# A change to a kernel

A Trainium2 kernel in Tile for eight cores. Each change is traced through the code before it is run; then its result is given, and at the end why.

## The inputs

From the reference program:

~~~python
D_MODEL = 1024
BATCH = 1
SEQ = 512
DEPTH = 1
CHUNK = 64
MIX_WIDTH = D_MODEL
ATTN_WIDTH = MIX_WIDTH // 2
ATTN_HEAD_DIM = 64
ATTN_HEADS = ATTN_WIDTH // ATTN_HEAD_DIM
ATTN_KV_HEADS = max(1, ATTN_HEADS // 4)
ATTN_GROUP = ATTN_HEADS // ATTN_KV_HEADS
WINDOW = 128
WIN_CHUNKS = WINDOW // CHUNK
DN_WIDTH = MIX_WIDTH - ATTN_WIDTH
DN_HEAD_DIM = 128
DN_HEADS = DN_WIDTH // DN_HEAD_DIM
DN_CONV_WIDTH = 4
N_EXPERTS = 32
TOP_K = 4
D_FF = D_MODEL
SWIGLU_LIMIT = 7.0
SWIGLU_ALPHA = 1.702
MOE_BLOCK = 128
NORM_EPS = 1e-6
IN_SIZES = (ATTN_HEADS * ATTN_HEAD_DIM, ATTN_KV_HEADS * ATTN_HEAD_DIM, ATTN_KV_HEADS * ATTN_HEAD_DIM,
            DN_WIDTH, DN_WIDTH, DN_WIDTH, DN_WIDTH, DN_HEADS, DN_HEADS)
IN_WIDTH = sum(IN_SIZES)
IN_SPLITS = tuple(int(s) for s in np.cumsum(IN_SIZES)[:-1])
kernel_name = "hybrid_swa_sink_gdn_moe_block"
~~~

The reference program's inputs, by name, type and shape, before any split over the cores:

~~~text
x: bfloat16 [1, 512, 1024]
norm_mix_w: bfloat16 [1, 1024]
w_in: bfloat16 [1, 1024, 2824]
attn_q_norm_w: bfloat16 [1, 64]
attn_k_norm_w: bfloat16 [1, 64]
attn_sinks: bfloat16 [1, 8]
dn_conv_w: bfloat16 [1, 4, 1536]
dn_a_log: bfloat16 [1, 4]
dn_dt_bias: bfloat16 [1, 4]
dn_out_norm_w: bfloat16 [1, 128]
w_out: bfloat16 [1, 1024, 1024]
norm_ffn_w: bfloat16 [1, 1024]
router_w: bfloat16 [1, 1024, 32]
router_b: bfloat16 [1, 32]
expert_w_gate_up: bfloat16 [1, 32, 1024, 2048]
expert_b_gate_up: bfloat16 [1, 32, 2048]
expert_w_down: bfloat16 [1, 32, 1024, 1024]
expert_b_down: bfloat16 [1, 32, 1024]
~~~

## The kernel

This version passes the check below. Parts that the changes do not touch are left out, as marked.

~~~python
from concourse import mybir, bass
BF = mybir.dt.bfloat16
F = mybir.dt.float32
I32 = mybir.dt.int32
A = mybir.AluOpType
AF = mybir.ActivationFunctionType
X = mybir.AxisListType.X
E8 = ("core_a", "core_b", "hbm")
RG = [list(range(8))]
EPS = 1e-6
C = 128
def input_shard_spec():
# ... lines 13 to 17 left out
class Arena:
    def __init__(self, pool, limit):
        self.pool, self.limit, self.held, self.names = pool, limit, [], {}
    def __call__(self, name, shape, dtype, s, e):
# ... lines 22 to 27 left out
        self.place(name, size, s, e)
        return self.pool.tile(shape, dtype, name=name, tag=name, offset=self.names[name])
    def place(self, name, size, s, e):
        off = 0
        for o, z, s2, e2 in sorted(self.held):
            if s2 <= e and s <= e2 and o < off + size and off < o + z:
                off = o + z
        assert off + size <= self.limit, (name, off, size, [(q, sum(h[1] for h in self.held if h[2] <= q <= h[3])) for q in range(s, e + 1)])
        self.held.append((off, size, s, e))
        self.names[name] = off
def kernel(tc, ins, outs):
    nc = tc.nc
    V, S, G, T, P = nc.vector, nc.scalar, nc.gpsimd, nc.tensor, nc.sync
    out = outs[0]
    sp = nc.sync.partition_id()
    ap_ = nc.scalar.partition_id()
    vp = nc.vector.partition_id()
    S.preload_act_table_set("natural_log_exp_and_others")
    E = mybir.EngineType
    SYNC = mybir.DependencyInfo(mybir.DependencyClass.Sync, mybir.DependencyReason.DATA)
    def merge(gens, until=None):
        while gens:
            for g in list(gens):
                try:
                    next(g)
                except StopIteration:
                    gens.remove(g)
                    if g is until:
                        return
    with tc.sbuf_pool(name="sb", bufs=1) as pool, tc.psum_pool(name="pp", bufs=8) as pp:
        al = Arena(pool, 207 * 1024)
        def ps(dt=F):
            return pp.tile([128, 512] if dt == F else [128, 1024], dt, name="ps", tag="ps")
        spans = [(0, 60)] * 3 + [(0, 52)] * 3 + [(40, 60)] * 3
        for e in range(3):
# ... lines 63 to 68 stand in the diff
        Wp = al("Wp", [128, 8, 648], BF, 0, 19)
        wlo = al("wlo", [128, 8, 128], BF, 0, 19)
        wo = al("wo", [128, 8, 1024], BF, 0, 35)
        wmix = al("wmix", [128, 8], BF, 0, 10)
        wqk2 = al("wqk2", [64, 2], BF, 0, 29)
        sinks = al("sinks", [128, 1], BF, 0, 29)
        cw = al("cw", [4, 384], BF, 0, 10)
        par = al("par", [128, 2], BF, 0, 10)
        onw = al("onw", [128, 64], BF, 0, 29)
        wffn = al("wffn", [64, 1024], BF, 0, 39)
# ... lines 79 to 82 left out
        bcol = al("bcol", [128, 8, 8], BF, 0, 39)
        xo = al("xo", [64, 1024], BF, 0, 39)
        for t in range(4):
            P.dma_start(out=x_sb[:, t, :], in_=x[0, 128 * t : 128 * (t + 1), :])
        wv = ins["w_in"][0].rearrange("(p k) n -> p k n", k=8)
        cwv = ins["dn_conv_w"][0]
# ... lines 89 to 104 stand in the diff
        P.dma_start(out=W[:, :, 392:520], in_=wv[:, :, bass.ds(hd * 128 + 768, 128)])
        P.dma_start(out=W[:, :, 520:584], in_=wv[:, :, bass.ds(hd * 128 + hf * 64 + 1792, 64)])
        P.dma_start(out=W[:, :, 584:648], in_=wv[:, :, bass.ds(hd * 128 + (1 - hf) * 64 + 1792, 64)])
        P.dma_start(out=W[:, :, 0:64], in_=wv[:, :, bass.ds(sp * 64, 64)])
        P.dma_start(out=W[:, :, 64:128], in_=wv[:, :, bass.ds((sp // 4) * 64 + 512, 64)])
# ... lines 110 to 115 stand in the diff
        P.dma_start(out=wr[:], in_=ins["router_w"][0].rearrange("(p k) n -> p k n", k=8))
        P.dma_start(out=wffk[:], in_=ins["norm_ffn_w"][0].rearrange("(p k) -> p k", k=8))
        P.dma_start(out=wffn[:], in_=ins["norm_ffn_w"][0].partition_broadcast(64))
        P.dma_start(out=rb[:], in_=ins["router_b"][0].partition_broadcast(64))
        P.dma_start(out=xo[:], in_=x[0, bass.ds(sp * 64, 64), :])
        P.dma_start(out=bdn[:], in_=ins["expert_b_down"][0])
        P.dma_start(out=bcol[:], in_=ins["expert_b_gate_up"][0].rearrange("e (a p m) -> p (e a) m", a=2, m=8))
        wgu_d, wd_d = ins["expert_w_gate_up"], ins["expert_w_down"]
        wt = {}
        def load_w(e, j, after=None):
            wt[e, j] = w = al("w%d%d" % (e % 3, j), [128, 8, 1024], BF, 0, 0)
            src = (
# ... lines 128 to 131 left out
            for q in range(2):
                d = P.dma_start(out=w[:, 4 * q : 4 * q + 4, :], in_=src[:, 4 * q : 4 * q + 4, :])
                if after is not None:
                    tc.add_manual_dep(d.ins, after.ins.name, SYNC)
# ... lines 136 to 138 left out
        identf = al("identf", [128, 128], F, 0, 60)
        identb = al("identb", [128, 128], BF, 0, 60)
        onesf = al("onesf", [128, 128], F, 0, 60)
# ... lines 142 to 148 stand in the diff
        mB = al("mB", [128, 4, 128], BF, 0, 29)
        sel4 = al("sel4", [4, 4, 128], BF, 0, 10)
        neg = al("neg", [1, 64], F, 0, 29)
        iota_i = al("iota_i", [128, C], I32, 0, 10)
        iota1 = al("iota1", [128, C], BF, 0, 60)
        V.memset(onesb[:], 1.0)
# ... lines 155 to 157 left out
        G.affine_select(out=identb[:], in_=onesb[:], pattern=[[-1, 128]], compare_op=A.is_equal, fill=0.0, base=0, channel_multiplier=1)
        V.memset(onesf[:], 1.0)
        G.affine_select(out=identf[:], in_=onesf[:], pattern=[[-1, 128]], compare_op=A.is_equal, fill=0.0, base=0, channel_multiplier=1)
        G.affine_select(out=sel4[:], in_=onesb[0:4, :].unsqueeze(1).to_broadcast([4, 4, 128]),
                        pattern=[[-1, 4], [0, 128]], compare_op=A.is_equal, fill=0.0, base=0, channel_multiplier=1)
        pads = [al("pad%d" % g, [128, 516], BF, 0, 19) for g in range(3)]
        for g in range(3):
            V.memset(pads[g][:, 0:3], 0.0)
        G.affine_select(out=trile[:], in_=onesf[:], pattern=[[1, 128]], compare_op=A.is_ge, fill=0.0, base=0, channel_multiplier=-1)
# ... lines 167 to 173 stand in the diff
                G.affine_select(out=b3, in_=o3, pattern=[[-n, 128 // n], [0, n]], compare_op=A.is_ge, fill=0.0, base=0, channel_multiplier=1)
                G.affine_select(out=b3, in_=b3, pattern=[[n, 128 // n], [0, n]], compare_op=A.is_ge, fill=0.0, base=n - 1, channel_multiplier=-1)
            G.iota(iota_i[:], pattern=[[1, C]], base=1, channel_multiplier=0)
            G.tensor_copy(iota1[:], iota_i[:])
            G.tensor_scalar(mB[:, 0, :], blk[:, 0, :], -1.0, None, A.mult)
            for i in (1, 2):
                G.tensor_tensor(mB[:, i, :], blk[:, i, :], blk[:, i - 1, :], A.subtract)
            G.tensor_tensor(mB[:, 3, :], onesb[:], blk[:, 2, :], A.subtract)
        def rsq(o, i, n):
            p = o.shape[0]
            S.activation(o, i, AF.Ln, scale=1.0 / n, bias=epst[0:p, :])
            S.activation(o, o, AF.Exp, scale=-0.5)
        def warm(n):
            pw_ = ps()
            for _ in range(n):
                T.matmul(pw_[:], lhsT=onesb[:], rhs=wz[:], start=True, stop=True)
        def fl(ap):
# ... lines 191 to 197 stand in the diff
        ss = al("ss", [128, 4], F, 0, 10)
        rs = al("rs", [128, 4], F, 0, 29)
        junk = al("junk", [128, 1024], BF, 0, 19)
        junk2 = al("junk2", [128, 1024], BF, 0, 10)
        par3 = al("par3", [128, 3], F, 0, 29)
        wmf = al("wmf", [128, 8], F, 0, 10)
        xk = x_sb[:].rearrange("p t (f k) -> p t k f", k=8)
        def wscale(eng, c0, c1):
            eng.tensor_tensor(Wp[:, :, c0:c1], W[:, :, c0:c1], wmix[:].unsqueeze(2).to_broadcast([128, 8, c1 - c0]), A.mult)
        pts = []
        for t in range(4):
            pt = ps(BF)
            pts.append(pt)
            for k in range(8):
                T.transpose(pt[:, 128 * k : 128 * (k + 1)], xk[:, t, k, :], identb[:])
# ... lines 213 to 219 stand in the diff
        ssq(0)
# ... lines 221 to 236 stand in the diff
                d = dst[:, 128 * t : 128 * (t + 1)]
                T.matmul(d, lhsT=cols[:, t : t + 1].to_broadcast([128, 128]), rhs=identf[:], start=True, stop=mask is None)
                if mask is not None:
                    T.matmul(d, lhsT=identb[:], rhs=mask[:], start=False, stop=True)
        diag = al("diag", [128, 3, 4, 128], BF, 0, 19)
        pcs = []
        for j in range(4):
            pc = ps()
            pcs.append(pc)
# ... lines 246 to 252 stand in the diff
        def proj(g):
            c0 = 264 + 128 * g
            pg = ps()
            pgs.append(pg)
            for k in range(8):
                T.matmul(pg[:], lhsT=Wp[:, k, c0 : c0 + 128], rhs=xT[:, k, :], start=(k == 0), stop=(k == 7))
# ... lines 259 to 266 left out
        def tokp(t):
            pt = ps()
            for k in range(8):
                lh = xT[:, k, 128 * t : 128 * (t + 1)]
                T.matmul(pt[:, 0:264], lhsT=lh, rhs=Wp[:, k, 0:264], start=(k == 0), stop=(k == 7), skip_group_check=True)
                if k < 7:
                    T.matmul(pt[:, 0:128], lhsT=lh, rhs=wlo[:, k, :], start=False, stop=False, skip_group_check=True)
                if k == 6:
                    lh7 = xT[:, 7, 128 * t : 128 * (t + 1)]
                    T.matmul(pt[:, 0:128], lhsT=lh7, rhs=wlo[:, 7, :], start=False, stop=False, skip_group_check=True)
            S.activation(tok[:, t, :], pt[:, 0:264], AF.Copy, scale=rs[:, t : t + 1])
        pr = ps()
        proj(0)
        rowbc(pr, rs)
        S.copy(Rb[:], pr[:])
# ... lines 282 to 287 stand in the diff
        pad_(1)
# ... lines 289 to 297 stand in the diff
        S.preload_act_table_set("natural_log_exp_and_others")
        sq = [al("sq%d" % i, [128, 512], BF, 10, 19) for i in range(2)]
        V.tensor_tensor(sq[0][:], kT[:], kT[:], A.mult)
        V.tensor_tensor(sq[1][:], qT[:], qT[:], A.mult)
        tokp(1)
        pss = ps()
        for i in range(2):
# ... lines 305 to 311 stand in the diff
        vtm = al("vtm", [128, 4, 128], BF, 10, 29)
        for t in range(4):
            tl = slice(128 * t, 128 * (t + 1))
            T.transpose(pk[:, tl], kT[:, tl], identb[:])
            T.transpose(pv[:, tl], vT[:, tl], identb[:])
        V.tensor_copy(fl(ktm[:]), pk[:, 0:512])
        V.tensor_copy(fl(vtm[:]), pv[:, 0:512])
        tokp(3)
        pkk, pqk = ps(), ps()
        dA = al("dA", [128, 512], F, 20, 29)
        dQ = al("dQ", [128, 512], F, 20, 29)
        Br = al("Br", [128, 4, 128], BF, 20, 29)
        Bl = al("Bl", [128, 3, 4, 128], BF, 20, 29)
        X0 = al("X0", [128, 4, 128], BF, 20, 29)
        intra = al("intra", [128, 4, 128], BF, 20, 29)
# ... lines 327 to 329 left out
        cwk, eq, ekend, egl, beta = (ecol[:, i, :] for i in range(5))
        kw = al("kw", [128, 4, 128], BF, 20, 29)
        ke = al("ke", [128, 4, 128], BF, 20, 29)
        vb = al("vb", [128, 4, 128], BF, 20, 29)
        vh = vp // 2
        def decay():
            for t in range(4):
                tl = slice(128 * t, 128 * (t + 1))
                T.matmul(pkk[:, tl], lhsT=kT[:, tl], rhs=kT[:, tl], start=True, stop=True)
                T.matmul(pqk[:, tl], lhsT=kT[:, tl], rhs=qT[:, tl], start=True, stop=True)
            y = al("y", [128, 2, 4], F, 10, 29)
            y1 = al("y1", [128, 2, 4], F, 10, 29)
            V.tensor_scalar(y[:, 0, :], tok[:, :, bass.ds(vh + 256, 1)].rearrange("p t o -> p (t o)"), -1.0, None, A.mult)
            V.tensor_scalar(y[:, 1, :], tok[:, :, bass.ds(vh + 260, 1)].rearrange("p t o -> p (t o)"), par3[:, 1:2], None, A.add)
            V.scalar_tensor_tensor(out=y1[:], in0=y[:], scalar=-1.0, in1=y[:], op0=A.mult, op1=A.min)
            S.activation(y1[:], y1[:], AF.Exp)
            S.activation(y1[:], y1[:], AF.Ln, bias=1.0)
            yield
            V.scalar_tensor_tensor(out=y1[:], in0=y[:], scalar=0.0, in1=y1[:], op0=A.max, op1=A.add)
            pG = ps()
            T.matmul(pG[:, 0:4], lhsT=trile[:], rhs=y1[:, 1, :], start=True, stop=True)
            T.matmul(pG[:, 4:8], lhsT=onesf[:], rhs=y1[:, 1, :], start=True, stop=True)
            tmp = al("tmp", [128, 3, 4], F, 10, 29)
            V.scalar_tensor_tensor(out=tmp[:, 0, :], in0=lnn[:, 0:4], scalar=-0.5, in1=y1[:, 0, :], op0=A.mult, op1=A.subtract)
            V.tensor_scalar(tmp[:, 1, :], lnn[:, 4:8], -0.5, -2.4260151319598084, A.mult, A.add)
            V.tensor_scalar(tmp[:, 2, :], lnn[:, 0:4], -0.5, None, A.mult)
            V.tensor_scalar(lnb, y1[:, 0, :], -1.0, None, A.mult)
            yield
            nA = par3[:, 2:3]
            V.scalar_tensor_tensor(out=rowA, in0=pG[:, 0:4], scalar=nA, in1=tmp[:, 0, :], op0=A.mult, op1=A.add)
            V.scalar_tensor_tensor(out=colS, in0=pG[:, 0:4], scalar=par3[:, 0:1], in1=tmp[:, 2, :], op0=A.mult, op1=A.add)
# ... lines 361 to 392 stand in the diff
        def mm2(p, lh, rh):
# ... lines 394 to 399 stand in the diff
                T.transpose(py[:, 128 * i : 128 * (i + 1)], xx[:, i, :], identb[:])
            yy = newt("Y0%d" % h)
            S.copy(fl(yy[:]), py[:, 0:256])
            yy = yy[:]
            yield
            for lv in range(3):
                bb = Bl[:, lv, 2 * h : 2 * h + 2, :]
                n1, nt = newt("n1%d" % h), newt("nt%d" % h)
                p1, p2 = ps(), ps()
                mm2(p2, bb, yy)
                mm2(p1, yy, bb)
                S.activation(fl(nt[:]), p2[:, 0:256], AF.Copy, scale=-1.0)
                V.tensor_copy(fl(n1[:]), p1[:, 0:256])
                yield
                qt, z = newt("qt%d" % h), newt("z%d" % h)
                p4, p3 = ps(), ps()
                mm2(p4, nt, xx)
                mm2(p3, n1, nt)
                V.tensor_tensor(fl(z[:]), p4[:, 0:256], fl(xx), A.add)
                S.activation(fl(qt[:]), p3[:, 0:256], AF.Copy, scale=-1.0)
                if lv < 2:
                    zt = newt("zt%d" % h)
                    p5 = ps()
                    mm2(p5, xx, nt)
                    V.tensor_tensor(fl(zt[:]), p5[:, 0:256], fl(yy), A.add)
                yield
                xn = newt("xn%d%d" % (lv, h))
                p6 = ps()
                mm2(p6, qt, z)
                V.tensor_tensor(fl(xn[:]), p6[:, 0:256], fl(z[:]), A.add)
                if lv < 2:
                    yn = newt("yn%d%d" % (lv, h))
                    p7 = ps()
                    mm2(p7, z, qt)
                    V.tensor_tensor(fl(yn[:]), p7[:, 0:256], fl(zt[:]), A.add)
                    yy = yn[:]
                xx = xn[:]
                yield
            cur[h] = xx
        cat = al("cat", [128, 4, 128], BF, 20, 29)
        gz = al("gz", [128, 4, 64], F, 10, 29)
        def attention():
# ... lines 442 to 467 left out
            for t in range(4):
                tl = slice(128 * t, 128 * (t + 1))
# ... lines 470 to 474 left out
            S.copy(ak[:], pkT[0:64, :])
            yield
            psc = ps()
            for t in range(4):
# ... lines 479 to 483 left out
                else:
                    T.matmul(psc[0:64, 64:128], lhsT=onesf[0:1, 0:64], rhs=neg[:], start=True, stop=True)
            yield
            am = al("am", [128, 4, 4], F, 20, 29)
            mx, nm, sm, es = am[:, 0, :], am[:, 1, :], am[:, 2, :], am[:, 3, :]
            V.tensor_reduce(mx, psc[:].rearrange("p (t k) -> p t k", t=4), axis=X, op=A.max)
            V.tensor_scalar(mx, mx, 0.125, snk[:], A.mult, A.max)
            V.tensor_scalar(nm, mx, -1.0, None, A.mult)
            yield
            Pb = al("Pb", [128, 4, 128], BF, 20, 29)
            for t in range(4):
                S.activation(Pb[:, t, :], psc[:, 128 * t : 128 * (t + 1)], AF.Exp, scale=0.125, bias=nm[:, t : t + 1], accum_out=sm[:, t : t + 1])
                if t == 1:
                    yield
            S.activation(es, nm, AF.Exp, bias=snk[:])
            yield
            V.tensor_add(sm, sm, es)
            V.reciprocal(sm, sm)
            pPT = ps(BF)
            for t in range(4):
                T.transpose(pPT[:, 128 * t : 128 * (t + 1)], Pb[:, t, :], identb[:])
            PT = al("PT", [128, 4, 128], BF, 20, 29)
            S.copy(fl(PT[:]), pPT[:, 0:512])
            yield
            pO = ps()
            for t in range(4):
                o1 = pO[64:128, 64 * t : 64 * t + 64]
                o0 = pO[0:64, 64 * t : 64 * t + 64]
                T.matmul(o1, lhsT=PT[:, t, 64:128], rhs=vA[:, t, :], start=True, stop=True)
# ... lines 513 to 535 stand in the diff
        junkb = al("junkb", [128, 512], BF, 20, 39)
        wn = []
# ... lines 538 to 548 left out
        S.activation(fl(wnn[:]), pw[:, 128:512], AF.Copy, scale=-1.0)
        usb = al("usb", [128, 3, 128], F, 20, 29)
        S.copy(fl(usb[:]), pu[:, 128:512])
        for t in range(4):
            tl = slice(128 * t, 128 * (t + 1))
            if t:
# ... lines 555 to 557 left out
                V.tensor_tensor(vn[:], pv_[:, 0:128], usb[:, t - 1, :], A.add)
            if t < 3:
                pS = ps()
                T.matmul(pS[:, 0:128], lhsT=ke[:, t, :], rhs=vn[:], start=True, stop=True)
# ... lines 562 to 564 left out
                else:
                    V.scalar_tensor_tensor(out=Sbn[:], in0=Sf[:], scalar=egl[:, t : t + 1], in1=pS[:, 0:128], op0=A.mult, op1=A.add)
                if t < 2:
                    Sfn = al("Sf%d" % t, [128, 128], F, 20, 29)
                    if t == 0:
                        S.copy(Sfn[:], pS[:, 0:128])
                    else:
                        V.scalar_tensor_tensor(out=Sfn[:], in0=Sf[:], scalar=egl[:, t : t + 1], in1=pS[:, 0:128], op0=A.mult, op1=A.add)
                    Sf = Sfn
            po = ps()
            T.matmul(po[:, 0:128], lhsT=intra[:, t, :], rhs=vn[:], start=True, stop=True)
            if t:
                T.matmul(po[:, 128:256], lhsT=qT[:, tl], rhs=Sb[:], start=True, stop=True)
                qs = al("qs%d" % t, [128, 128], F, 20, 29)
                S.activation(qs[:], po[:, 128:256], AF.Copy, scale=eq[:, t : t + 1])
                V.tensor_tensor(osb[:, t, :], po[:, 0:128], qs[:], A.add)
            else:
                S.copy(osb[:, t, :], po[:, 0:128])
# ... lines 583 to 585 left out
        snd = al("snd", [128, 8, 64], BF, 20, 29)
        rsq(orr[:], orr[:], 128)
        V.tensor_tensor(gz[:], osb[:, :, 0:64], gz[:], A.mult)
        V.tensor_tensor(cat[:, :, 64:128], gz[:], bc(orr[:], 64), A.mult)
        pt = ps(BF)
        for t in range(4):
            T.transpose(pt[:, 128 * t : 128 * (t + 1)], cat[:, t, :], identb[:])
# ... lines 593 to 611 stand in the diff
        V.memset(lg[:, 32:40], -3e38)
        pms = []
        for hh in range(2):
            sl = slice(512 * hh, 512 * hh + 512)
            pm = ps()
            for r in range(8):
                mm0 = T.matmul(pm[0:64, :], lhsT=rcv[:, r, :], rhs=wo[:, r, sl], start=(r == 0), stop=(r == 7))
                if hh == 0 and r == 0:
# ... lines 620 to 625 stand in the diff
        for k in range(8):
            T.transpose(pht[:, 64 * k : 64 * (k + 1)], hk[:, k, :], identf[0:64, 0:64])
        V.tensor_add(hss[:, 2:3], hss[:, 0:1], hss[:, 1:2])
        rs2 = hss[:, 2:3]
        rsq(rs2, rs2, 1024)
        hTf = hT[:].rearrange("p k f -> p (k f)")
        V.tensor_copy(hTf, pht[:])
# ... lines 633 to 646 stand in the diff
        S.activation(eg[:], lg[:, 0:32], AF.Exp, bias=gt[:, 0:1])
        V.memset(m8[:, 4:8], -3e38)
# ... lines 649 to 670 stand in the diff
        S.copy(gT[:], pgt[0:32, 0:64])
        S.preload_act_table_set("sigmoid_and_others")
        pbs = []
        for hh in range(2):
            sl = slice(512 * hh, 512 * hh + 512)
            pb = ps()
# ... lines 677 to 706 stand in the diff
                pz = ps()
                for i, e in enumerate(es_):
                    T.matmul(pz[:], lhsT=SgT[e][:, t, :], rhs=Y[e][:, 512 * hh : 512 * hh + 512], start=(i == 0), stop=(i == len(es_) - 1))
                dst(hh, t, pz)
        xes = {}
        def gather(e):
            xes[e] = xe = al("xe%d" % (e % 2), [128, 8, C], BF, 40, 60)
            for hh in range(2):
                px = ps()
                for k in range(4):
                    for t in range(4):
                        mm = T.matmul(px[:, C * k : C * (k + 1)], lhsT=hv[:, t, 4 * hh + k, :], rhs=S1[:, e, t, :], start=(t == 0), stop=(t == 3))
                (S.copy if hh else V.tensor_copy)(xe[:, 4 * hh : 4 * hh + 4, :].rearrange("p k c -> p (k c)"), px[:, 0 : 4 * C])
            return mm
        def d1(hh, t, pz):
            (S.copy if t % 2 else V.tensor_copy)(acc[:, t, hh, :], pz[:])
        def d2(hh, t, pz):
            V.tensor_tensor(part[hh][:, t, :], pz[:], acc[:, t, hh, :], A.add)
        g0 = gather(0)
# ... lines 726 to 731 stand in the diff
            wuv = wt[e, 1][:].rearrange("p k (f m) -> p k m f", m=8)
            wd = wt[e, 2]
            for j in range(2):
# ... lines 735 to 756 stand in the diff
            for t in range(4):
                T.transpose(pst[0:C, 128 * t : 128 * (t + 1)], Sg[:, e, t, :], identb[:])
            sgt = al("sgt%d" % e, [C, 4, 128], BF, 40, 60)
            S.copy(sgt[:].rearrange("p t c -> p (t c)"), pst[0:C, 0:512])
# ... lines 761 to 794 stand in the diff
~~~

## The check

Each version is built for the chip and then run in the instruction-level simulator with its race detector on. The run must end, and the outputs must be finite and agree with the reference within bounds. A version can fail by a data race, a semaphore race, a deadlock, NaN or inf, wrong values, a read of memory that it has not written, or a refusal by the build. The simulator fills memory that was never written with NaN and refuses most reads of bytes that still belong to an earlier tile. Tile gives a tile its slot at its first write; tiles of one tag take their slots in the order in which the code first writes them, while other ready work may be reordered; a deadlock over slots is found when the kernel is built.

## Change 1, to the kernel above

~~~diff
--- before.py
+++ after.py
@@ -63,6 +63,13 @@
             for j in range(3):
                 s0, e0 = spans[3 * e + j]
                 al.place("w%d%d" % (e, j), 16384, s0, e0)
+        for nm, kb, s0 in (
+            [("acc", 8, 40), ("S1", 4, 40), ("Sg", 4, 40)]
+            + [("y%d_" % e, 2, 50) for e in range(4)]
+            + [("sgt%d" % e, 1, 40) for e in range(4)]
+            + [("xe0", 2, 40), ("xe1", 2, 40), ("act0", 2, 50), ("act1", 2, 50), ("ga0", 2, 50), ("ga1", 2, 50), ("eex", 2, 50), ("up", 2, 50)]
+        ):
+            al.place(nm, kb * 1024, s0, 60)
         x = ins["x"]
         x_sb = al("x_sb", [128, 4, 1024], BF, 0, 10)
         W = al("W", [128, 8, 648], BF, 0, 10)
@@ -89,16 +96,10 @@
         S.dma_start(out=wmix[:], in_=ins["norm_mix_w"][0].rearrange("(p k) -> p k", k=8))
         hd = ap_ // 2
         hf = ap_ % 2
-        S.dma_start(out=par[:, 0:1], in_=ins["dn_a_log"][0, bass.ds(hd, 1)].partition_broadcast(128))
         S.dma_start(out=cw[:, 0:128], in_=cwv[:, bass.ds(hd * 128 + 512, 128)])
         S.dma_start(out=cw[:, 128:256], in_=cwv[:, bass.ds(hd * 128, 128)])
         S.dma_start(out=cw[:, 256:320], in_=cwv[:, bass.ds(hd * 128 + hf * 64 + 1024, 64)])
         S.dma_start(out=cw[:, 320:384], in_=cwv[:, bass.ds(hd * 128 + (1 - hf) * 64 + 1024, 64)])
-        S.dma_start(out=par[:, 1:2], in_=ins["dn_dt_bias"][0, bass.ds(hd, 1)].partition_broadcast(128))
-        S.dma_start(out=wqk2[:, 0:1], in_=ins["attn_q_norm_w"][0].unsqueeze(1))
-        S.dma_start(out=wqk2[:, 1:2], in_=ins["attn_k_norm_w"][0].unsqueeze(1))
-        S.dma_start(out=sinks[:], in_=ins["attn_sinks"][0, bass.ds(ap_, 1)].partition_broadcast(128))
-        S.dma_start(out=onw[:], in_=ins["dn_out_norm_w"][0, bass.ds(hf * 64, 64)].partition_broadcast(128))
         hd = sp // 2
         hf = sp % 2
         P.dma_start(out=W[:, :, 264:392], in_=wv[:, :, bass.ds(hd * 128 + 1280, 128)])
@@ -110,6 +111,12 @@
         P.dma_start(out=W[:, :, 256:264], in_=wv[:, :, 2816:2824])
         P.dma_start(out=W[:, :, 128:192], in_=wv[:, :, bass.ds((sp // 4) * 64 + 640, 64)])
         P.dma_start(out=W[:, :, 192:256], in_=wv[:, :, bass.ds(hd * 128 + hf * 64 + 2304, 64)])
+        P.dma_start(out=par[:, 0:1], in_=ins["dn_a_log"][0, bass.ds(hd, 1)].partition_broadcast(128))
+        P.dma_start(out=par[:, 1:2], in_=ins["dn_dt_bias"][0, bass.ds(hd, 1)].partition_broadcast(128))
+        P.dma_start(out=wqk2[:, 0:1], in_=ins["attn_q_norm_w"][0].unsqueeze(1))
+        P.dma_start(out=wqk2[:, 1:2], in_=ins["attn_k_norm_w"][0].unsqueeze(1))
+        P.dma_start(out=sinks[:], in_=ins["attn_sinks"][0, bass.ds(sp, 1)].partition_broadcast(128))
+        P.dma_start(out=onw[:], in_=ins["dn_out_norm_w"][0, bass.ds(hf * 64, 64)].partition_broadcast(128))
         wov = ins["w_out"][0]
         P.dma_start(out=wo[0:64, :, :], in_=wov[0:512, :].rearrange("(r p) n -> p r n", p=64))
         P.dma_start(out=wo[64:128, :, :], in_=wov[512:1024, :].rearrange("(r p) n -> p r n", p=64))
@@ -142,7 +149,7 @@
         onesb = al("onesb", [128, 128], BF, 0, 60)
         wz = al("wz", [128, 512], BF, 0, 45)
         trile = al("trile", [128, 128], F, 0, 29)
-        trilt = al("trilt", [128, 128], F, 0, 60)
+        trib = al("trib", [128, 128], BF, 0, 60)
         negS = al("negS", [128, 128], BF, 0, 29)
         negI = al("negI", [128, 128], BF, 0, 29)
         blk = al("blk", [128, 3, 128], BF, 0, 29)
@@ -167,7 +174,7 @@
         G.affine_select(out=negS[:], in_=wz[:, 0:128], pattern=[[1, 128]], compare_op=A.is_gt, fill=-1e30, base=0, channel_multiplier=-1)
         G.affine_select(out=negI[:], in_=wz[:, 0:128], pattern=[[1, 128]], compare_op=A.is_ge, fill=-1e30, base=0, channel_multiplier=-1)
         def late_consts():
-            G.affine_select(out=trilt[:], in_=onesf[:], pattern=[[1, 128]], compare_op=A.is_gt, fill=0.0, base=0, channel_multiplier=-1)
+            G.affine_select(out=trib[:], in_=onesb[:], pattern=[[1, 128]], compare_op=A.is_gt, fill=0.0, base=0, channel_multiplier=-1)
             for i, n in enumerate((2, 8, 32)):
                 b3 = blk[:, i, :].rearrange("p (a b) -> p a b", b=n)
                 o3 = onesb[:].rearrange("p (a b) -> p a b", b=n)
@@ -191,7 +198,7 @@
             return ap.rearrange("p t c -> p (t c)")
         def bc(col4, n):
             return col4.unsqueeze(2).to_broadcast([col4.shape[0], 4, n])
-        man = tc.manual_schedule(engines={E.PE, E.Activation, E.DVE})
+        man = tc.manual_schedule(engines={E.PE, E.Activation, E.DVE, E.Pool})
         man.__enter__()
         warm(5)
         xT = al("xT", [128, 8, 512], BF, 0, 19)
@@ -213,7 +220,7 @@
         def evac(eng, t):
             eng(xT[:, :, 128 * t : 128 * (t + 1)], pts[t][:].rearrange("p (k f) -> p k f", k=8))
         def ssq(t):
-            if t % 2 == 0:
+            if t != 1:
                 S.activation(junk[:], x_sb[:, t, :], AF.Square, accum_out=ss[:, t : t + 1])
             else:
                 V.scalar_tensor_tensor(out=junk2[:], in0=x_sb[:, t, :], scalar=1.0, in1=x_sb[:, t, :], op0=A.mult, op1=A.mult, accum_out=ss[:, t : t + 1])
@@ -221,16 +228,16 @@
         evac(V.tensor_copy, 0)
         ssq(1)
         evac(S.copy, 1)
-        S.activation(par3[:, 0:1], par[:, 0:1], AF.Exp)
         ssq(2)
         evac(V.tensor_copy, 2)
         evac(V.tensor_copy, 3)
+        ssq(3)
         wscale(V, 264, 392)
         wscale(G, 392, 520)
-        late_consts()
-        ssq(3)
+        wscale(G, 520, 648)
         rsq(rs[:], ss[:], 1024)
         S.preload_act_table_set("silu_and_others")
+        warm(4)
         Rb = al("Rb", [128, 512], F, 0, 19)
         def rowbc(dst, cols, mask=None):
             for t in range(4):
@@ -246,7 +253,6 @@
             T.matmul(pc[:, 0:384], lhsT=sel4[:, j, :], rhs=cw[:], start=True, stop=True)
         for j in range(4):
             V.tensor_tensor(diag[:, :, j, :], pcs[j][:, 0:384].rearrange("p (g m) -> p g m", g=3), identf[:].unsqueeze(1).to_broadcast([128, 3, 128]), A.mult)
-        wscale(V, 520, 648)
         fT = [al("fT%d" % g, [128, 512], BF, 10, 29) for g in range(3)]
         kT, qT, vT = fT
         pgs = []
@@ -282,6 +288,8 @@
         proj(1)
         pad_(0)
         conv(0)
+        wscale(G, 128, 264)
+        late_consts()
         V.tensor_copy(wmf[:], wmix[:])
         V.tensor_tensor(Wp[:, :, 0:128], W[:, :, 0:128], wmix[:].unsqueeze(2).to_broadcast([128, 8, 128]), A.mult)
         proj(2)
@@ -289,9 +297,6 @@
         conv(1)
         for k in range(8):
             V.scalar_tensor_tensor(out=wlo[:, k, :], in0=W[:, k, 0:128], scalar=wmf[:, k : k + 1], in1=Wp[:, k, 0:128], op0=A.mult, op1=A.subtract)
-        wscale(V, 128, 264)
-        V.tensor_copy(par3[:, 1:2], par[:, 1:2])
-        V.tensor_scalar(par3[:, 2:3], par3[:, 0:1], -1.0, None, A.mult)
         pad_(2)
         tokp(0)
         conv(2)
@@ -305,7 +310,10 @@
             for t in range(4):
                 T.matmul(pss[:, 4 * i + t : 4 * i + t + 1], lhsT=sq[i][:, 128 * t : 128 * (t + 1)], rhs=onesb[:, 0:1], start=True, stop=True)
         lnn = al("lnn", [128, 8], F, 10, 29)
+        S.activation(par3[:, 0:1], par[:, 0:1], AF.Exp)
         S.activation(lnn[:], pss[:, 0:8], AF.Ln, bias=epst[:])
+        V.tensor_copy(par3[:, 1:2], par[:, 1:2])
+        V.tensor_scalar(par3[:, 2:3], par3[:, 0:1], -1.0, None, A.mult)
         tokp(2)
         pk, pv = ps(BF), ps(BF)
         ktm = al("ktm", [128, 4, 128], BF, 10, 29)
@@ -361,32 +369,29 @@
             V.scalar_tensor_tensor(out=rowQ, in0=pG[:, 0:4], scalar=nA, in1=tmp[:, 1, :], op0=A.mult, op1=A.add)
             V.tensor_scalar(Gt, pG[:, 4:8], nA, None, A.mult)
             V.tensor_tensor(kend, colS, Gt, A.add)
-            prA, prQ = ps(), ps()
+            prA = ps()
             rowbc(prA, rowA, negS)
             for t in range(4):
                 tl = slice(128 * t, 128 * (t + 1))
                 S.activation(dA[:, tl], prA[:, tl], AF.Exp, bias=colS[:, t : t + 1])
             yield
-            for h in range(2):
-                hl = slice(256 * h, 256 * h + 256)
-                ts = slice(2 * h, 2 * h + 2)
-                V.tensor_tensor(fl(Br[:, ts, :]), pkk[:, hl], dA[:, hl], A.mult)
-                def msk(dst, i):
-                    V.tensor_tensor(dst, Br[:, ts, :], mB[:, i, :].unsqueeze(1).to_broadcast([128, 2, 128]), A.mult)
-                msk(X0[:, ts, :], 0)
-                V.tensor_tensor(X0[:, ts, :], X0[:, ts, :], identb[:].unsqueeze(1).to_broadcast([128, 2, 128]), A.add)
-                msk(Bl[:, 0, ts, :], 1)
             S.activation(ecol[:], col[:, 0:5, :], AF.Exp)
-            yield
-            G.tensor_tensor(Bl[:, 1], Br[:], mB[:, 2, :].unsqueeze(1).to_broadcast([128, 4, 128]), A.mult)
-            G.tensor_tensor(Bl[:, 2], Br[:], mB[:, 3, :].unsqueeze(1).to_broadcast([128, 4, 128]), A.mult)
+        def late_decay():
+            yield
+            yield
             G.tensor_tensor(vb[:], vtm[:], bc(beta, 128), A.mult)
             G.tensor_tensor(kw[:], ktm[:], bc(cwk, 128), A.mult)
-            G.tensor_tensor(ke[:], ktm[:], bc(ekend, 128), A.mult)
+            prQ = ps()
             rowbc(prQ, rowQ, negI)
+            yield
             for t in range(4):
                 tl = slice(128 * t, 128 * (t + 1))
                 S.activation(dQ[:, tl], prQ[:, tl], AF.Exp, bias=colS[:, t : t + 1])
+                if t == 1:
+                    yield
+            G.tensor_tensor(ke[:], ktm[:], bc(ekend, 128), A.mult)
+            yield
+            V.tensor_tensor(fl(intra[:]), pqk[:], dQ[:], A.mult)
         cur = [None, None]
         def newt(n):
             return al(n, [128, 2, 128], BF, 20, 29)
@@ -394,6 +399,16 @@
             for i in range(2):
                 T.matmul(p[:, 128 * i : 128 * (i + 1)], lhsT=lh[:, i, :], rhs=rh[:, i, :], start=True, stop=True)
         def solve(h):
+            hl = slice(256 * h, 256 * h + 256)
+            ts = slice(2 * h, 2 * h + 2)
+            V.tensor_tensor(fl(Br[:, ts, :]), pkk[:, hl], dA[:, hl], A.mult)
+            def msk(eng, dst, i):
+                eng.tensor_tensor(dst, Br[:, ts, :], mB[:, i, :].unsqueeze(1).to_broadcast([128, 2, 128]), A.mult)
+            msk(V, X0[:, ts, :], 0)
+            V.tensor_tensor(X0[:, ts, :], X0[:, ts, :], identb[:].unsqueeze(1).to_broadcast([128, 2, 128]), A.add)
+            msk(V, Bl[:, 0, ts, :], 1)
+            msk(G, Bl[:, 1, ts, :], 2)
+            msk(G, Bl[:, 2, ts, :], 3)
             py = ps(BF)
             xx = X0[:, 2 * h : 2 * h + 2, :]
             for i in range(2):
@@ -513,23 +528,31 @@
                 T.matmul(o0, lhsT=PT[:, t, 0:64], rhs=vM[:, t, :], start=True, stop=True)
             yield
             V.tensor_tensor(cat[:, :, 0:64], pO[:, 0:256].rearrange("p (t d) -> p t d", t=4), bc(sm, 64), A.mult)
+        def ogate():
+            for _ in range(4):
+                yield
             ez = al("ez", [128, 4, 64], F, 10, 29)
             z4 = tok[:, :, 192:256]
-            V.tensor_scalar(ez[:], z4, -80.0, None, A.max)
+            G.tensor_scalar(ez[:], z4, -80.0, None, A.max)
+            G.tensor_tensor(gz[:], z4, onw[:].unsqueeze(1).to_broadcast([128, 4, 64]), A.mult)
+            yield
+            yield
             S.activation(ez[:], ez[:], AF.Exp, scale=-1.0)
             yield
-            G.tensor_scalar(ez[:], ez[:], 1.0, None, A.add)
-            G.tensor_tensor(gz[:], z4, onw[:].unsqueeze(1).to_broadcast([128, 4, 64]), A.mult)
-            yield
-            V.reciprocal(ez[:], ez[:])
+            S.activation(ez[:], ez[:], AF.Ln, bias=1.0)
+            yield
+            S.activation(ez[:], ez[:], AF.Exp, scale=-1.0)
             G.tensor_tensor(gz[:], gz[:], ez[:], A.mult)
         gd, ga_ = decay(), attention()
         live = [gd, ga_]
         merge(live, gd)
-        live = [solve(0), solve(1)] + live
-        last = live[1]
-        merge(live, last)
-        V.tensor_tensor(fl(intra[:]), pqk[:], dQ[:], A.mult)
+        live = [solve(0), solve(1), late_decay()] + live + [ogate()]
+        merge(live)
+        rcv = al("rcv", [128, 8, 64], BF, 29, 39)
+        hn = al("hn", [128, 4, 1024], BF, 29, 60)
+        gat_ = al("gat_", [128, 4, 32], F, 29, 52)
+        col_ = tc.collective(replica_groups=RG, shared_outs=[rcv[:], gat_[:], hn[:]], sems=3)
+        cc = col_.__enter__()
         Sf, Sb = None, None
         orr = al("orr", [128, 4], F, 20, 29)
         osb = al("osb", [128, 4, 128], F, 20, 29)
@@ -593,19 +616,16 @@
         sndv = snd[:].rearrange("p s f -> p (s f)")
         S.copy(sndv[:, 0:256], pt[:, 0:256])
         V.tensor_copy(sndv[:, 256:512], pt[:, 256:512])
-        warm(10)
-        biasT = al("biasT", [64, 128], BF, 30, 60)
-        pbt = ps(BF)
-        T.transpose(pbt[0:64, 0:128], bcol[:].rearrange("p a m -> p (a m)"), identb[:])
-        S.copy(biasT[:], pbt[0:64, 0:128])
+        warm(5)
+        bcf = al("bcf", [128, 4, 2, 8], F, 30, 60)
+        V.tensor_copy(bcf[:, :, 0, :], bcol[:].rearrange("p (e a) m -> p e a m", a=2)[:, :, 0, :])
+        V.tensor_scalar(bcf[:, :, 1, :], bcol[:].rearrange("p (e a) m -> p e a m", a=2)[:, :, 1, :], 1.0, None, A.add)
         wrf = al("wrf", [128, 8, 32], F, 20, 39)
         V.tensor_tensor(wrf[:], wr[:], wffk[:].unsqueeze(2).to_broadcast([128, 8, 32]), A.mult)
-        rcv = al("rcv", [128, 8, 64], BF, 30, 39)
-        with tc.collective(replica_groups=RG, shared_outs=[rcv[:]], sems=1) as cc:
-            inc = cc.remote_dma_broadcast_einops(rcv[:], snd[:], remote_sem=cc.sems[0], rearrange="R p S f -> S p R f")
-            cc.wait_inc(cc.sems[0], inc, acquire=[rcv[:]])
+        inc = cc.remote_dma_broadcast_einops(rcv[:], snd[:], remote_sem=cc.sems[0], rearrange="R p S f -> S p R f")
+        cc.wait_inc(cc.sems[0], inc, acquire=[rcv[:]])
         hres = al("hres", [64, 1024], F, 30, 60)
-        hw = al("hw", [64, 1024], BF, 30, 39)
+        hw = al("hw", [64, 1024], F, 30, 39)
         hss = al("hss", [64, 4], F, 30, 39)
         hT = al("hT", [128, 8, 64], F, 30, 39)
         lg = al("lg", [64, 40], F, 30, 39)
@@ -620,6 +640,7 @@
                     first = mm0
             V.tensor_tensor(hres[:, sl], pm[0:64, :], xo[:, sl], A.add)
             S.activation(junkb[0:64, 0:512], hres[:, sl], AF.Square, accum_out=hss[:, hh : hh + 1])
+            G.tensor_tensor(hw[:, sl], hres[:, sl], wffn[:, sl], A.mult)
         load_w(1, 2, after=first)
         pht = ps()
         hk = hres[:].rearrange("p (f k) -> p k f", k=8)
@@ -633,14 +654,13 @@
         plg = ps()
         for k in range(8):
             T.matmul(plg[0:64, 0:32], lhsT=hT[:, k, :], rhs=wrf[:, k, :], start=(k == 0), stop=(k == 7))
-        G.tensor_tensor(hw[:, 0:512], hres[:, 0:512], wffn[:, 0:512], A.mult) if False else None
         pay = al("pay", [64, 1024], BF, 30, 45)
-        pgt_ = al("pgt_", [64, 64], BF, 30, 45)
+        pgt_ = al("pgt_", [64, 32], F, 30, 45)
         mr = al("mr", [64, 40], F, 30, 39)
         m8 = al("m8", [64, 8], F, 30, 39)
         gt = al("gt", [64, 4], F, 30, 39)
         eg = al("eg", [64, 32], F, 30, 39)
-        gg = al("gg", [64, 32], F, 30, 45)
+        gg = pgt_
         V.scalar_tensor_tensor(out=lg[:, 0:32], in0=plg[0:64, 0:32], scalar=rs2, in1=rb[:], op0=A.mult, op1=A.add)
         V.max(out=m8[:], in_=lg[:, 0:32])
         V.tensor_scalar(gt[:, 0:1], m8[:, 0:1], -1.0, None, A.mult)
@@ -649,22 +669,15 @@
         V.match_replace(out=mr[:], in_to_replace=m8[:], in_values=lg[:], imm_value=3e38)
         V.scalar_tensor_tensor(out=eg[:], in0=mr[:, 0:32], scalar=3e38, in1=eg[:], op0=A.is_equal, op1=A.mult, accum_out=gt[:, 1:2])
         V.reciprocal(gt[:, 1:2], gt[:, 1:2])
-        V.tensor_scalar(gg[:], eg[:], gt[:, 1:2], None, A.mult)
-        V.tensor_scalar(pgt_[:, 0:32], eg[:], gt[:, 1:2], None, A.mult)
-        V.tensor_tensor(pgt_[:, 32:64], gg[:], pgt_[:, 0:32], A.subtract)
-        V.scalar_tensor_tensor(out=pay[:], in0=hres[:], scalar=rs2, in1=wffn[:], op0=A.mult, op1=A.mult)
-        hn = al("hn", [128, 4, 1024], BF, 40, 60)
-        gat_ = al("gat_", [128, 4, 64], BF, 40, 52)
-        with tc.collective(replica_groups=RG, shared_outs=[gat_[:]], sems=1) as cc:
+        V.tensor_scalar(pgt_[:], eg[:], gt[:, 1:2], None, A.mult)
+        S.activation(pay[:, 0:512], hw[:, 0:512], AF.Copy, scale=rs2)
+        V.tensor_scalar(pay[:, 512:1024], hw[:, 512:1024], rs2, None, A.mult)
+        for dst, src, i in ((gat_, pgt_, 1), (hn, pay, 2)):
             inc = cc.remote_dma_broadcast_einops(
-                gat_[:], pgt_[:].rearrange_multi_partition("(p t) f -> p t f", t=4), remote_sem=cc.sems[0], repeat="R p t f -> S (R p) t f"
+                dst[:], src[:].rearrange_multi_partition("(p t) f -> p t f", t=4), remote_sem=cc.sems[i], repeat="R p t f -> S (R p) t f"
             )
-            cc.wait_inc(cc.sems[0], inc, acquire=[gat_[:]])
-        with tc.collective(replica_groups=RG, shared_outs=[hn[:]], sems=1) as cc:
-            inc = cc.remote_dma_broadcast_einops(
-                hn[:], pay[:].rearrange_multi_partition("(p t) f -> p t f", t=4), remote_sem=cc.sems[0], repeat="R p t f -> S (R p) t f"
-            )
-            cc.wait_inc(cc.sems[0], inc, acquire=[hn[:]])
+            cc.wait_inc(cc.sems[i], inc, acquire=[dst[:]])
+        col_.__exit__(None, None, None)
         pgt = ps()
         T.transpose(pgt[0:32, 0:64], gg[:], identf[0:64, 0:64])
         gT = al("gT", [32, 64], BF, 40, 45)
@@ -677,30 +690,30 @@
             pbs.append(pb)
             T.matmul(pb[0:64, :], lhsT=gT[:], rhs=bdn[:, sl], start=True, stop=True)
             V.tensor_tensor(hres[:, sl], pb[0:64, :], hres[:, sl], A.add)
-        warm(14)
-        Gm = al("Gm", [128, 4, 4], F, 40, 60)
-        V.tensor_tensor(Gm[:], gat_[:, :, bass.ds(vp * 4, 4)], gat_[:, :, bass.ds(vp * 4 + 32, 4)], A.add)
-        M = al("M", [128, 4, 4], F, 40, 60)
-        V.tensor_scalar(M[:], Gm[:], 0.0, None, A.is_gt)
-        r4 = al("r4", [128, 4], F, 40, 60)
-        V.tensor_reduce(r4[:], M[:].rearrange("p t e -> p e t"), axis=X, op=A.add)
+        warm(2)
+        Gm = gat_[:, :, bass.ds(vp * 4, 4)]
+        M = al("M", [128, 4, 4], BF, 40, 60)
+        V.tensor_scalar(M[:], Gm, 0.0, None, A.is_gt)
         ppos = ps()
-        T.matmul(ppos[:, 0:4], lhsT=trilt[:], rhs=r4[:], start=True, stop=True)
+        pp3 = ppos[:, 0:16].rearrange("p (t e) -> p t e", t=4)
+        for t in range(4):
+            T.matmul(pp3, lhsT=trib[:], rhs=M[:, t, :].unsqueeze(1).to_broadcast([128, 4, 4]), start=(t == 0), stop=False, skip_group_check=True)
+        for t in range(3):
+            T.matmul(pp3[:, t + 1 : 4, :], lhsT=identb[:], rhs=M[:, t, :].unsqueeze(1).to_broadcast([128, 3 - t, 4]), start=False, stop=(t == 2), skip_group_check=True)
         pos = al("pos", [128, 4, 4], F, 40, 60)
-        V.tensor_scalar(pos[:, 0, :], ppos[:, 0:4], 1.0, None, A.add)
-        for t in range(1, 4):
-            V.tensor_add(pos[:, t, :], pos[:, t - 1, :], M[:, t - 1, :])
-        V.tensor_tensor(pos[:], pos[:], M[:], A.mult)
+        V.scalar_tensor_tensor(out=pos[:], in0=pp3, scalar=1.0, in1=M[:], op0=A.add, op1=A.mult)
+        Gmf = al("Gmf", [128, 4, 4], F, 40, 60)
+        V.tensor_copy(Gmf[:], Gm)
+        warm(12)
         S1 = al("S1", [128, 4, 4, C], BF, 40, 60)
         Sg = al("Sg", [128, 4, 4, C], BF, 40, 60)
         for e in range(4):
             for t in range(4):
                 V.tensor_scalar(S1[:, e, t, :], iota1[:], pos[:, t, e : e + 1], None, A.is_equal)
-                G.tensor_scalar(Sg[:, e, t, :], iota1[:], pos[:, t, e : e + 1], Gm[:, t, e : e + 1], A.is_equal, A.mult)
+                G.tensor_scalar(Sg[:, e, t, :], iota1[:], pos[:, t, e : e + 1], Gmf[:, t, e : e + 1], A.is_equal, A.mult)
         man.__exit__(None, None, None)
         hv = hn[:].rearrange("p t (f k) -> p t k f", k=8)
         acc = al("acc", [128, 4, 2, 512], BF, 40, 60)
-        part = [al("part%d" % i, [128, 4, 512], BF, 53, 60) for i in range(2)]
         SgT, Y = [], []
         def scatter(es_, hh, dst):
             for t in range(4):
@@ -726,6 +739,14 @@
         for j in range(3):
             load_w(2, j, after=g0)
         for e in range(4):
+            if e == 3:
+                part = [al("part%d" % i, [128, 4, 512], BF, 53, 60) for i in range(2)]
+                red = [al("red%d" % i, [64, 512], BF, 53, 60) for i in range(2)]
+                fin = [al("fin%d" % i, [64, 512], BF, 53, 60) for i in range(2)]
+                gat = [al("gat%d" % i, [64, 8, 512], BF, 53, 60) for i in range(2)]
+                ro = [u[:] for u in red + gat]
+                col_ = tc.collective(replica_groups=RG, shared_outs=ro, shared_ins=[p_[:] for p_ in part], sems=4)
+                cc = col_.__enter__()
             xe = xes[e]
             act = al("act%d" % (e % 2), [128, 8, C], BF, 50, 60)
             wgv = wt[e, 0][:].rearrange("p k (f m) -> p k m f", m=8)
@@ -735,22 +756,24 @@
                 pgu = []
                 for a, wv_ in enumerate((wgv, wuv)):
                     pg = ps()
-                    b0 = (2 * e + a) * 8 + 4 * j
-                    T.matmul(pg[:, 0 : 4 * C], lhsT=biasT[:], rhs=identb[0:64, b0 : b0 + 4].unsqueeze(2).to_broadcast([64, 4, C]), start=True, stop=False, skip_group_check=True)
                     for m in range(4):
                         o = pg[:, C * m : C * (m + 1)]
                         for k in range(8):
-                            T.matmul(o, lhsT=wv_[:, k, 4 * j + m, :], rhs=xe[:, k, :], start=False, stop=(k == 7), skip_group_check=True)
+                            T.matmul(o, lhsT=wv_[:, k, 4 * j + m, :], rhs=xe[:, k, :], start=(k == 0), stop=(k == 7))
                     pgu.append(pg)
                 n = 4 * C
                 ga = al("ga%d" % j, [128, n], F, 50, 60)
                 ex = al("eex", [128, n], F, 50, 60)
                 up = al("up", [128, n], F, 50, 60)
-                V.tensor_scalar(ga[:], pgu[0][:, 0:n], 7.0, None, A.min)
+                for m in range(4):
+                    cl = slice(C * m, C * m + C)
+                    V.tensor_scalar(ga[:, cl], pgu[0][:, cl], bcf[:, e, 0, 4 * j + m : 4 * j + m + 1], 7.0, A.add, A.min)
                 S.activation(ex[:], ga[:], AF.Sigmoid, scale=1.702)
-                V.tensor_scalar(up[:], pgu[1][:, 0:n], 7.0, -7.0, A.min, A.max)
+                for m in range(4):
+                    cl = slice(C * m, C * m + C)
+                    V.tensor_scalar(up[:, cl], pgu[1][:, cl], bcf[:, e, 1, 4 * j + m : 4 * j + m + 1], -6.0, A.add, A.max)
                 V.tensor_tensor(ga[:], ga[:], ex[:], A.mult)
-                V.scalar_tensor_tensor(out=act[:, 4 * j : 4 * j + 4, :].rearrange("p m c -> p (m c)"), in0=up[:], scalar=1.0, in1=ga[:], op0=A.add, op1=A.mult)
+                V.scalar_tensor_tensor(out=act[:, 4 * j : 4 * j + 4, :].rearrange("p m c -> p (m c)"), in0=up[:], scalar=8.0, in1=ga[:], op0=A.min, op1=A.mult)
             if e < 3:
                 gather(e + 1)
             pst = ps(BF)
@@ -761,34 +784,39 @@
             SgT.append(sgt)
             y = al("y%d_" % e, [C, 1024], BF, 50, 60)
             Y.append(y)
-            for hh in range(2):
-                py = ps()
-                for m in range(8):
-                    T.matmul(py[0:C, :], lhsT=act[:, m, :], rhs=wd[:, m, 512 * hh : 512 * hh + 512], start=(m == 0), stop=(m == 7))
-                if e < 3:
-                    S.copy(y[:, 512 * hh : 512 * hh + 512], py[0:C, :])
-                else:
-                    S.copy(y[:, 512 * hh : 512 * hh + 256], py[0:C, 0:256])
-                    V.tensor_copy(y[:, 512 * hh + 256 : 512 * hh + 512], py[0:C, 256:512])
-                    scatter([3], hh, d2)
+            pys = [ps(), ps()]
+            def down(hh, m0, m1):
+                for m in range(m0, m1):
+                    T.matmul(pys[hh][0:C, :], lhsT=act[:, m, :], rhs=wd[:, m, 512 * hh : 512 * hh + 512], start=(m == 0), stop=(m == 7))
+            def yev(hh):
+                c = 512 * hh
+                S.copy(y[:, c : c + 256], pys[hh][0:C, 0:256])
+                V.tensor_copy(y[:, c + 256 : c + 512], pys[hh][0:C, 256:512])
+            down(0, 0, 8)
+            yev(0)
+            if e < 3:
+                down(1, 0, 8)
+                yev(1)
+            else:
+                down(1, 0, 5)
+                scatter([3], 0, d2)
+                down(1, 5, 8)
+                yev(1)
+                scatter([3], 1, d2)
             if e == 0:
                 for j in range(3):
                     load_w(3, j)
             if e == 2:
                 for hh in range(2):
                     scatter([0, 1, 2], hh, d1)
-        red = [al("red%d" % i, [64, 512], BF, 53, 60) for i in range(2)]
-        fin = [al("fin%d" % i, [64, 512], BF, 53, 60) for i in range(2)]
-        gat = [al("gat%d" % i, [64, 8, 512], BF, 53, 60) for i in range(2)]
         for hh in range(2):
-            with tc.collective(replica_groups=RG, shared_outs=[red[hh][:]], shared_ins=[part[hh][:]], sems=1) as cc:
-                inc = cc.remote_dma_broadcast_einops(
-                    red[hh][:].rearrange_multi_partition("(p t) f -> p t f", t=4), part[hh][:], remote_sem=cc.sems[0], reduce="R (S p) t n -> S p t n", op=A.add
-                )
-                cc.wait_inc(cc.sems[0], inc, acquire=[red[hh][:]], acquire_for_writing=[part[hh][:]])
+            inc = cc.remote_dma_broadcast_einops(
+                red[hh][:].rearrange_multi_partition("(p t) f -> p t f", t=4), part[hh][:], remote_sem=cc.sems[hh], reduce="R (S p) t n -> S p t n", op=A.add
+            )
+            cc.wait_inc(cc.sems[hh], inc, acquire=[red[hh][:]], acquire_for_writing=[part[hh][:]])
+        for hh in range(2):
             V.tensor_tensor(fin[hh][:], red[hh][:], hres[:, 512 * hh : 512 * hh + 512], A.add)
-        for hh in range(2):
-            with tc.collective(replica_groups=RG, shared_outs=[gat[hh][:]], sems=1) as cc:
-                inc = cc.remote_dma_broadcast_einops(gat[hh][:], fin[hh][:], remote_sem=cc.sems[0], repeat="R p f -> S p R f")
-                cc.wait_inc(cc.sems[0], inc, acquire=[gat[hh][:]])
+            inc = cc.remote_dma_broadcast_einops(gat[hh][:], fin[hh][:], remote_sem=cc.sems[2 + hh], repeat="R p f -> S p R f")
+            cc.wait_inc(cc.sems[2 + hh], inc, acquire=[gat[hh][:]])
             P.dma_start(out=out[0].rearrange("(r p) d -> p r d", p=64)[:, :, 512 * hh : 512 * hh + 512], in_=gat[hh][:])
+        col_.__exit__(None, None, None)
~~~

### Trace

1. Hunks in order.
 - Arena: names from `acc` to `up` are placed early.
 - Small loads move from `S` to `P`, indexed by `sp`.
 - `trilt` (F) becomes `trib` (BF).
 - Pool joins `manual_schedule`.
 - `ssq`, `wscale`, `late_consts` and the `par3` writes move.
 - `decay` is split into `decay` and `late_decay`; the masks go into `solve`.
 - `ogate` is split from attention.
 - One collective over `rcv`, `gat_`, `hn` opens before the state loop, with 3 semaphores.
 - `biasT` becomes `bcf`; `hw` becomes F on Pool; `pgt_` becomes F [64,32].
 - Positions come from PE.
 - Expert biases move to DVE; `down`/`yev` are added.
 - At e == 3 a collective over `red`, `gat`, `part` opens, with 4 semaphores.

2. Do the pre-placed sizes match? `acc` is 4·2·512·2 = 8192, `S1` 4·4·128·2 = 4096, `y` 2048, `sgt` 1024, `xe` 2048, `act` 2048, `ga`/`eex`/`up` 2048. All match. The call body that reuses placed names is left out; `w%d%d` already goes through `place` and then `al`.

3. Space at times 50 to 52, in bytes.
 - Weights 9·16384 = 147456; pre-placed 45056; sum 192512.
 - `hn` 8192 and `hres` 4096 bring 204800.
 - `identf`, `onesf`, `identb`, `onesb`, `trib`, `iota1` add 2048, giving 206848.
 - `bcf` 256, `gat_` 512, `M` 32, `pos` 64, `Gmf` 64 give 207776.
 - The limit is 211968, so 4192 remain for unseen small tiles. Fragmentation depends on left-out tiles, so no refusal follows from the print.

4. Is `par`, span (0,10), overwritten before its later read? `S.activation(par3[:, 0:1], par[:, 0:1], AF.Exp)` now stands beside `lnn`, span (10,29). `place` treats equal endpoints as overlapping, so tiles starting at 10 cannot share its bytes. Tiles starting at 20 (`dA`, `Br`) are written further down. The Exp also follows the preload of `natural_log_exp_and_others`, and `nA = par3[:, 2:3]` is read only in `decay`.

5. Pool order. `wscale(G, 392, 520)`, `(520, 648)` and `(128, 264)`, then `late_consts`. `proj(1)` and `proj(2)` read columns 392 to 648, after their writes. `tokp(0)` reads 0:264; 0:128 comes from V and 128:264 from G, both earlier. `mB` is written in `late_consts` and first read in `solve`. The Pool operands `Br`, `mB`, `tok`, `hres`, `wffn` are in SBUF. The Trainium skill's PSUM page bars GpSimd from PSUM, and none of these breaks it.

6. PSUM slots in the merge. `pkk` lives until `solve(1)`'s first step, `pqk` until `late_decay`'s end, and `prQ` spans two yields. Attention holds at most `psc` or `pO` over a yield in the printed lines. A solve step holds at most three (`p4`, `p3`, `p5`), all read before its yield. Sum 2 + 1 + 1 + 3 = 7 of 8. Some attention lines are unseen.
 `late_decay` reads `beta`, `cwk`, `ekend` from `ecol`, whose Exp ends `decay`, and `merge(live, gd)` has finished that. `intra` is written before `merge(live)` returns.

7. `ogate`: z ≥ −80 gives exp at most 5.5e34, finite. Ln(1+·) then Exp(−·) gives the sigmoid. `ez` and `gz` are written by Pool before ACT reads `ez`. No NaN arises.

8. Positions by hand. Matmuls t = 0..3 with `trib` add, to all 16 columns, the counts from partitions below p. `start=(t == 0)` covers the whole range. The identity matmuls add `M[:,0]` to t 1..3, `M[:,1]` to 2..3, `M[:,2]` to 3. `(ppos + 1)*M` is the earlier formula, in small integers. `Gm` as F in `gat_` matches `pgt_`'s 32 columns.

9. Expert arithmetic. The gate is min(g + b, 7). Up is max(u + b + 1, −6), then min 8, which equals clamp(u + b, ±7) + 1. `bcf[:, :, 1, :]` carries the +1.
 In `pg`, each m group runs k = 0..7 to its end before the next `start`. The PSUM page says `first_mm` clears bits and not data, so finished columns stay.
 `down(1, 0, 5)` leaves `pys[1]` open while `scatter` writes other tiles, each with its own bank; k continues at 5 without a start. That is sound.

10. First collective. Entry follows the merge; `rcv`, `gat_`, `hn` begin at 29, so they overlap no (20,29) tile. The three sends use semaphores 0, 1, 2, one each, and `acquire` precedes each local read. All three are destinations of pushes, with sources `snd`, `pgt_`, `pay` not listed. Early readiness of a destination is harmless, since no local instruction touches it before its acquire.

11. Last collective. Does the same reasoning cover `part`? Entry now stands at the head of e == 3: `shared_ins=[p_[:] for p_ in part]`, with `part` just allocated and never written. The writes come later, in `d2`: `V.tensor_tensor(part[hh][:, t, :], pz[:], acc[:, t, hh, :], A.add)`, four for hh = 0 and four for hh = 1. In the old code the collective for `part[hh]` was entered after all of them.

12. Who reads `part`? The pushes list only what peers write. Only the reduce lists a source, and its wait carries `acquire_for_writing=[part[hh][:]]`. Here it goes with a source that other cores read; the pattern `R (S p) t n -> S p t n` sums all eight cores' parts for one slice. So peers pull from `part`, and between entry and the wait it is lent out.
 Trip hh = 0: core A finishes its own `d2` and issues the reduce. Its local writes of `part[0]` are ordered before it. What orders core B's `d2` writes before A's read? B's readiness was given at entry, when `part` had no writer. No semaphore printed between entry and the reduce carries B's writes to A; `sems[hh]` counts completion of the reduce itself.

13. Could the reduce call send its own readiness? The print shows no such argument, and the Trainium skill does not say. That stays open. On the printed lines, B's DVE write of `part` and A's DMA read of the same bytes are unordered. The DMA page's rule, that a dependent DMA is ordered by the awaited completion of what it reads, finds no counterpart here.

14. Remaining places. `red`, `gat` (53,60) may lie over w1 bytes, last read at e = 1 and released before entry. `fin` is written after both waits, and the sends use semaphores 2 and 3. These close.

15. Weighing: arithmetic, slots and operands hold; space is tight but appears to fit. The one place without a closing line is `part`, shared with peers before `d2` writes it. The forecast is a data race on `part` between a core's late writes and its peers' reducing reads, with a pass left possible if the reduce call itself announces its sources.

Verdict before the run: it fails with a data race (chance of passing: 42 in 100).

### Result

The version failed with a data race.

~~~text
concourse.bass_interp.WorkerRaceCondition: Worker process crashed during simulation: 1 (exit code 1), 2 (exit code 1), 3 (exit code 1), 4 (exit code 1), 6 (exit code 1), 7 (exit code 1), 8 (exit code 1)
Worker 1 raised bass_rust.RaceCondition: Multi-core race on part0_1883: prior op issued by core 0, current op issued by core 4 (detected on core 0)
READ(part0_1883) without proper synchronization with prior op WRITE(part0_1883) which is core 0 DVE instruction #244, but this READ is only synchronized with core 0 DVE instructions through #170.
Prior Instruction I-2081 : DVE TensorTensor wait:S[PE_88]>=1133 out=[dt.bfloat16@part0_1883_set:[[2048, 128], [1, 512]]] in=[dt.float32@ps_2079_set:[[512, 128], [1, 512]], dt.bfloat16@acc_1103_set:[[4096, 128], [1, 512]]] op=AluOpType.add  update:S[DVE_88]++1 layer=timed_kernel
Current Instruction I-2108 :  PL RemoteDMABroadcastHostgenTriggerAnt wait:S[monotonic_255]>=R[Pool_monotonic_255_cnt] out=[dt.bfloat16@red0_1885_set:[[512, 64], [1, 512]]] in=[dt.bfloat16@part0_1883_set:[[2048, 128], [1, 2048]]] contiguous_bytes=1024 remote_sem=104 remote_sem_name=collective_3_88 local_sem_update=SyncUpdate(sync_type='semaphore', id=121, ant_name='DMAHOSTGEN1_88', update_mode='sem-add-imm', update_value=16, update_reg=None) src_stride_d=4194304 src_stride_i=262144 src_stride_j=1024 dst_stride_s=0 dst_stride_i=1048576 dst_stride_j=262144 dim_i=16 dim_j=4 dst_shared=False cce=1  [cut]
Prior Instruction Traceback:
File "kernel.py", line 802, in kernel
scatter([3], 0, d2)
File "kernel.py", line 723, in scatter
dst(hh, t, pz)
File "kernel.py", line 737, in d2
V.tensor_tensor(part[hh][:, t, :], pz[:], acc[:, t, hh, :], A.add)
~~~

## Trying a fix

Step 12 found it: core 4's reducing read, I-2108, pulls core 0's `part0_1883`, while I-2081, a `d2` write and core 0's DVE #244, lies past #170, the last one covered. Entering after the loop makes readiness follow all writes, of `part[1]` too.

~~~diff
--- before.py
+++ after.py
@@ -746,6 +746,4 @@
                 gat = [al("gat%d" % i, [64, 8, 512], BF, 53, 60) for i in range(2)]
                 ro = [u[:] for u in red + gat]
-                col_ = tc.collective(replica_groups=RG, shared_outs=ro, shared_ins=[p_[:] for p_ in part], sems=4)
-                cc = col_.__enter__()
             xe = xes[e]
             act = al("act%d" % (e % 2), [128, 8, C], BF, 50, 60)
@@ -810,4 +808,6 @@
                 for hh in range(2):
                     scatter([0, 1, 2], hh, d1)
+        col_ = tc.collective(replica_groups=RG, shared_outs=ro, shared_ins=[p_[:] for p_ in part], sems=4)
+        cc = col_.__enter__()
         for hh in range(2):
             inc = cc.remote_dma_broadcast_einops(
~~~

All eight `d2` writes now precede the readiness that peers wait for, as in the version that passed. The single collective with 4 semaphores stays, and no tile, byte or PSUM slot is added. `gat` is still lent before `fin` is written, but it is only a destination. What could remain is a second race or wrong values hidden behind this one, in the shared exit or the expert arithmetic; neither looks likely. Chance of passing: 84 in 100.

The patched version passed the check.

The run confirms that entering the last collective after the loop closes the race on `part`; it was not run on a chip. Only both hunks together were tested. The patch cures the fault and keeps the single collective with 4 semaphores. It gives up the early entry at the head of e == 3. The shared entry also holds `part[0]`'s reduce behind the writes of `part[1]`, which that reduce does not need.

## Why change 1 failed

Deciding rule, from the message and the code: where nothing else orders a peer's read, it is ordered only behind what precedes the owner's collective entry, so what the peers are to read of a shared source must be written before that entry. Before the change, the collective of each `part[hh]` was entered after the loop that wrote both.

On a chip this is harm too, though not run: a core running ahead may pull its peer's unwritten `part`, because the printed code and message show no ordering.

The trace in hindsight. The forecast was right. Steps 11 to 13 decided it, and the result settles step 13's doubt: the reduce did not supply the missing order.

Step 12 says "`sems[hh]` counts completion of the reduce itself"; it counts the reads of this core's source. Step 14 says "`fin` is written after both waits"; `wait_inc` holds no engine by default, and of the two counts `fin[hh]` waits only for the one acquired for `red[hh]`. Step 9 says "k continues at 5"; the loop variable of `down` is `m`. None of these changes the finding.

Step 3's sum recounts to 207776, leaving 4192. Steps 2, 3 and 6 rested partly on left-out lines.

To carry over. When a collective's entry is moved earlier or several are merged, check that every local write of a `shared_ins` buffer that the peers are to read stands before the entry, or is ordered before their reads by another signal that they wait for, since a reducing broadcast lets peers read it and the reduce's own semaphore does not announce those writes.
